# A change to a kernel

A Trainium2 kernel in raw Bass. Each change is traced through the code before it is run; then its result is given, and at the end why.

## The inputs

From the reference program:

~~~python
D_MODEL = 1024
BATCH = 1
SEQ = 512
DEPTH = 2
CHUNK = 64
N_EVEN = (DEPTH + 1) // 2
N_ODD = DEPTH // 2
RMS_EPS = 1e-6
ROPE_THETA = 10000.0
DN_HEADS = 4
DN_DK = 128
DN_DV = 128
DN_CONV = 4
DN_QK = DN_HEADS * DN_DK
DN_V = DN_HEADS * DN_DV
DIFF_HEADS = 4
DIFF_HD = 64
DIFF_QK = DIFF_HEADS * 2 * DIFF_HD
DIFF_V = DIFF_HEADS * 2 * DIFF_HD
Q_BLOCK = 128
IN0_SPLITS = (3 * DN_QK if DN_QK == DN_V else 2 * DN_QK + DN_V, DN_HEADS, DN_HEADS, DN_V, DIFF_QK, DIFF_QK, DIFF_V)
IN0_WIDTH = sum(IN0_SPLITS)
MIX0_OUT = DN_V + DIFF_V
CA_HEADS = 16
CA_HD = D_MODEL // CA_HEADS
CA_LEFT_CHUNKS = 8
REL_CLIP = 256
D_FF = 2816
FFN_CONV = 3
kernel_name = "hybrid_deltanet_diffattn_chunkband_convffn"
_drawn_inputs = setup_inputs
def setup_inputs(seed: int = 0) -> dict:
    key = jax.random.key(seed)
    ks = iter(jax.random.split(key, 40))
    def nrm(shape, scale):
        return jax.random.normal(next(ks), shape, jnp.float32) * scale
    def gain(shape):
        return 1.0 + nrm(shape, 0.02)
    dt = jnp.exp(jax.random.uniform(next(ks), (N_EVEN, DN_HEADS), jnp.float32, math.log(1e-3), math.log(1e-1)))
    return {
        "x": nrm((BATCH, SEQ, D_MODEL), 1.0),
        "even_norm_mix": gain((N_EVEN, D_MODEL)),
        "even_w_in": nrm((N_EVEN, D_MODEL, IN0_WIDTH), D_MODEL ** -0.5),
        "even_dn_conv": nrm((N_EVEN, DN_CONV, 2 * DN_QK + DN_V), DN_CONV ** -0.5),
        "even_dn_A_log": jnp.log(jax.random.uniform(next(ks), (N_EVEN, DN_HEADS), jnp.float32, 1.0, 16.0)),
        "even_dn_dt_bias": dt + jnp.log(-jnp.expm1(-dt)),
        "even_dn_norm": gain((N_EVEN, DN_DV)),
        "even_diff_lambda": nrm((N_EVEN, 4, DIFF_HD), 0.1),
        "even_diff_subln": gain((N_EVEN, 2 * DIFF_HD)),
        "even_w_out": nrm((N_EVEN, MIX0_OUT, D_MODEL), MIX0_OUT ** -0.5),
        "odd_norm_mix": gain((N_ODD, D_MODEL)),
        "odd_w_qkv": nrm((N_ODD, D_MODEL, 3 * CA_HEADS * CA_HD), D_MODEL ** -0.5),
        "odd_rel_bias": nrm((N_ODD, CA_HEADS, 2 * REL_CLIP + 1), 0.2),
        "odd_w_out": nrm((N_ODD, CA_HEADS * CA_HD, D_MODEL), (CA_HEADS * CA_HD) ** -0.5),
        "ffn_norm": gain((DEPTH, D_MODEL)),
        "ffn_w_in": nrm((DEPTH, D_MODEL, 2 * D_FF), D_MODEL ** -0.5),
        "ffn_conv_w": nrm((DEPTH, FFN_CONV, D_FF), FFN_CONV ** -0.5),
        "ffn_conv_b": nrm((DEPTH, D_FF), 0.01),
        "ffn_w_out": nrm((DEPTH, D_FF, D_MODEL), D_FF ** -0.5),
        "final_norm": gain((D_MODEL,)),
    }
def setup_inputs(seed=0):
    import zlib
    import numpy as np
    out = dict(_drawn_inputs(seed))
    spreads = {}
    factors = {'even_dn_norm': 6.875,
     'even_diff_subln': 4.756,
     'odd_norm_mix': 8.0,
     'odd_rel_bias': 3.428,
     'ffn_norm': 3.089,
     'ffn_conv_b': 8.0,
     'final_norm': 2.828}
    for name, (base, spread) in spreads.items():
        noise = np.random.default_rng([zlib.crc32(name.encode()), seed]).standard_normal(out[name].shape)
        drawn = base * np.exp(spread * noise) if base else spread * noise
        out[name] = __import__('jax').numpy.asarray(drawn.astype(out[name].dtype))
    for name, factor in factors.items():
        out[name] = (out[name] * factor).astype(out[name].dtype)
    return out
~~~

## The kernel

This version passes the check below. Parts that the changes do not touch are left out, as marked.

~~~python
import math
from contextlib import ExitStack
import numpy as np
import concourse.bass as bass
from concourse import mybir
F32 = mybir.dt.float32
R32 = mybir.dt.float32r
ALU = mybir.AluOpType
ACT = mybir.ActivationFunctionType
P = 128
S = 512
NB = S // P
D = 1024
KD = D // P
FF = 2816
JF = FF // P
HALVES = ((0, 12), (12, 10))
NH = 4
HD = 64
NPAIR = 8
EPS = 1e-6
QSCALE = HD ** -0.5
LAM_INIT = 0.8 - 0.6 * math.exp(0.0)
NEG = -1e30
REL = 256
GLEN = 640
ALPHA = 4
LINE = 40
C_Q, C_K, C_V, C_AB, C_GATE, C_FQ, C_FK, C_FV = 0, 512, 1024, 1536, 1544, 2056, 2568, 3080
PV_EVEN, PV_FFN, PV_ODD, PV_FIN, PV_DNC, PV_DNN, PV_SUB = 0, 8, 24, 32, 40, 88, 89
PV_CW = (P, 2 * P)
PV_CB = P + 66
PV_NORM = (PV_EVEN, PV_FFN, PV_ODD, PV_FFN + 8, PV_FIN)
C_ID, C_ONE, C_TRIU, C_STRICT, C_M16, C_M32, C_M64, C_M128, C_PERM = range(9)
C_COS, C_SIN, C_MASK = 9 * P, 9 * P + S, 9 * P + 2 * S
C_WIDTH = 9 * P + 3 * S
# ... lines 37 to 40 left out
    def put(n, m):
        c[:, n * P:(n + 1) * P] = m
# ... lines 43 to 57 left out
_DN = [("sq_c", 0), ("grow", 1), ("gcol", 0), ("rk", 0), ("kk", 0), ("rq", 0), ("qk", 1), ("ktok", 0), ("vtok", 1),
# ... lines 59 to 62 left out
DN_JOBS = [(f"{n}{h}", h + 2 * b) for n, b in _DN for h in (0, 1)]
DIFF_JOBS = [(f"s{j}", j % 2) for j in range(8)] + [("vt", 2)] + [(f"t{b}", 2) for b in range(4)] + [("oc", 2), ("ro", 2), ("pv", 3)] \
    + [("rot_q", 0), ("rot_k", 1)]
ODD_JOBS = [(f"s{j}", j % 2) for j in range(8)] + [("vt", 2)] + [(f"t{j}", 2) for j in range(8)] + [("pv", 3)]
XT_JOBS = [(f"x{k}", k % 4) for k in range(KD)]
NORM_JOBS = [("col", 1), ("row", 0)]
AB_JOBS = [("abT", 2), ("ab", 3)]
class Bank:
    def __init__(self):
        self.base, self.at = {}, [0] * 4
    def phase(self, name, jobs, times, lead=()):
        for j in lead:
            self.at[dict(jobs)[j]] += 1
        self.base[name] = (list(self.at), jobs)
        for _, b in jobs:
            self.at[b] += times
        for j in lead:
            self.at[dict(jobs)[j]] -= 1
    def use(self, phase, job, i):
        base, jobs = self.base[phase]
        b = dict(jobs)[job]
        mine = [n for n, bank in jobs if bank == b]
        return b, base[b] + len(mine) * i + mine.index(job)
BANK = Bank()
# ... lines 87 to 103 left out
UNIT = {}
# ... lines 105 to 108 left out
UNITS = _at
def build(nc, T, out):
    ctx = ExitStack()
    with ctx:
        def sb(name, shape, dt=F32, where=ctx):
            return where.enter_context(nc.sbuf_tensor(name, shape, dt))
        sems = {}
        def sem(name):
            if name not in sems:
                sems[name] = ctx.enter_context(nc.semaphore(name))
            return sems[name]
# ... lines 120 to 139 left out
        qs = [sb(f"qs{m}", [P, S], R32, place) for m in (0, 1)]
        kh = [sb(f"kh{m}", [P, S], R32, place) for m in (0, 1)]
        kl = [sb(f"kl{m}", [P, 32 + S], R32, place)[:, 32:] for m in (0, 1)]
        place.close()
# ... lines 144 to 150 left out
        epsc = sb("epsc", [P, 1])
        half = (slice(0, HD), slice(HD, P))
        gall = sb("gall", [P, NH, NB], F32, ctx)
        ball = sb("ball", [P, NH, NB], F32, ctx)
# ... lines 155 to 168 left out
        def cblk(n):
            return cst[:, n * P:(n + 1) * P]
        ident, ones, triu = cblk(C_ID), cblk(C_ONE), cblk(C_TRIU)
        def rows(a):
            return a.unsqueeze(1).broadcast_to([P, NB, P])
        def cols(a):
            return a.unsqueeze(2).broadcast_to([P, NB, P])
        def blk(t):
            return t.rearrange("p (b n) -> p b n", b=NB)
# ... lines 178 to 183 left out
        mix = ExitStack()
        own = ("gC", "sqq", "sqk", "qh", "kh", "decT", "decN", "qd", "qkD", "N", "A", "At", "A2", "A2t", "U")
        d = [{}, {}]
        for n in ("gC", "sqq", "sqk", "qh", "kh", "decT", "decN", "qd"):
            for h in (0, 1):
                d[h][n] = sb(f"dn_{n}{h}", [P, S], F32, mix)[:, :]
        for h, n in ((0, "qT"), (0, "kT"), (0, "vT"), (1, "qT"), (1, "kT"), (1, "vT"), (0, "gN"), (1, "gN")):
            d[h][n] = sb(f"dn_{n}{h}", [P, S], F32, mix)[:, :]
        for n in own[8:]:
            for h in (0, 1):
                d[h][n] = sb(f"dn_{n}{h}", [P, S], F32, mix)[:, :]
        gh, gc, eg, be, nr, vn, st = [], [], [], [], [], [], []
        for h in (0, 1):
            for n in ("E32", "E64"):
                d[h][n] = dx[n, h]
            for new, old in (("gbc", "decT"), ("kd", "kh"), ("kbg", "qh"), ("vb", "decN"), ("E128", "N"),
                             ("A4", "A"), ("A4t", "At"), ("A8", "A2"), ("T", "decT"), ("Y", "A2t"), ("wT", "E32"),
                             ("u", "E64"), ("sqo", "qd"), ("on", "A")):
# ... lines 202 to 219 left out
        aq = sb("aq", [P, S], F32, att)
        ak = sb("ak", [P, S], F32, att)
        qc1 = sb("qc1", [P, S], F32, att)
        av = sb("av", [P, NB, P], F32, att)
# ... lines 224 to 248 left out
        xscr = nc.dram_tensor("x_kept", (P, KD, S), F32).ap()
        grow = nc.dram_tensor("rel_bias_rows", (16, GLEN), F32).ap()
        gscr = nc.dram_tensor("rel_bias_extended", (16, P, GLEN), F32).ap()
        acc = [ctx.enter_context(nc.psum_tensor(f"acc{n}", [P, S], F32)) for n in range(4)]
        R = [ctx.enter_context(nc.psum_tensor(f"R{n}", [P, S], F32)) for n in range(4)]
        block = ctx.enter_context(nc.Block())
        def full(eng, phase, job, i):
            b, n = BANK.use(phase, job, i)
            eng.wait_ge(sem(f"R{b}_full"), n + 1)
            return R[b]
        def free(ins, phase, job, i):
            b, _ = BANK.use(phase, job, i)
            ins.then_inc(sem(f"R{b}_read"), 1)
        def read(eng, phase, job, i):
            b, n = BANK.use(phase, job, i)
            eng.wait_ge(sem(f"R{b}_read"), n + 1)
        def settled(eng, *waits):
            values = [v if isinstance(v, int) else eng.to_reg(v) for _, v in waits]
            eng.wait_ge(sem("cst_in"), 16)
            for (name, _), v in zip(waits, values):
                eng.wait_ge(sem(name), v)
        def is_full(phase, job, i):
            b, n = BANK.use(phase, job, i)
            return f"R{b}_full", n + 1
        def is_read(phase, job, i):
            b, n = BANK.use(phase, job, i)
            return f"R{b}_read", n + 1
        def dyn(t, k):
            return t[:, k, :] if isinstance(k, int) else t[:, bass.ds(k, 1), :].squeeze(1)
        ONE = KD * P
        def units_split_act(act, s, g, n=2 * ONE):
            act.wait_ge(sem(f"raw_full{s}"), 32 * (g + 1))
            if not (isinstance(g, int) and g == 0):
                act.wait_ge(sem(f"tile_full{s}"), 2 * g)
            nc.scalar.activation(wh[s][:, 0:n], raw[s][:, 0:n], ACT.Copy).then_inc(sem(f"w_head{s}"), 1)
        def units_split_dve(dve, s, g, n=2 * ONE):
            dve.wait_ge(sem(f"w_head{s}"), g + 1)
            nc.vector.tensor_tensor(wl[s][:, 0:n], raw[s][:, 0:n], wh[s][:, 0:n].bitcast(F32),
                                    ALU.subtract).then_inc(sem(f"w_tail{s}"), 1)
        def rest_split_act(act):
            nc.scalar.activation(wh[1][:, ONE:], raw[1][:, ONE:], ACT.Copy).then_inc(sem("rest_head"), 1)
        def rest_split_dve(dve, n):
            dve.wait_ge(sem("rest_head"), n + 1)
            nc.vector.tensor_tensor(wl[1][:, ONE:], raw[1][:, ONE:], wh[1][:, ONE:].bitcast(F32),
                                    ALU.subtract).then_inc(sem("rest_tail"), 1)
        @block.sync
        def _(sp):
            def load(s, g, pieces):
                if not (isinstance(g, int) and g == 0):
                    sp.wait_ge(sem(f"w_tail{s}"), g)
                for dst, src in pieces:
                    sp.dma_start(dst, src).then_inc(sem(f"raw_full{s}"), 16)
            def pair(s, w, c0, c1):
                v = raw[s][:, :].rearrange("p (t k n) -> p t k n", t=2, k=KD)
                wv = w.rearrange("(k p) n -> p k n", p=P)
                return [(v[:, 0, :, :], wv[:, :, bass.ds(c0, P)]), (v[:, 1, :, :], wv[:, :, bass.ds(c1, P)])]
            def one(s, w, c0):
                v = raw[s][:, 0:KD * P].rearrange("p (k n) -> p k n", k=KD)
                wv = w.rearrange("(k p) n -> p k n", p=P)
                return [(v[:, 0:4, :], wv[:, 0:4, bass.ds(c0, P)]), (v[:, 4:8, :], wv[:, 4:8, bass.ds(c0, P)])]
            def down(s, w, j0, count, c0):
                v = raw[s][:, 0:count * P].rearrange("p (k n) -> p k n", k=count)
                wv = w[j0 * P:(j0 + count) * P, :].rearrange("(k p) n -> p k n", p=P)
                h = count // 2
                return [(v[:, 0:h, :], wv[:, 0:h, bass.ds(c0, P)]), (v[:, h:count, :], wv[:, h:count, bass.ds(c0, P)])]
# ... lines 314 to 331 left out
            def out_proj(w, base, n):
                for i in (0, 1):
                    for s in (0, 1):
                        if (i, s) == (1, 1):
                            sp.wait_ge(sem("rest_tail"), n + 1)
                        load(s, i + base, pair(s, w, i * 512 + 256 * s, i * 512 + 256 * s + P))
            def mlp_loads(layer):
                wi, wo = T["ffn_w_in"][layer], T["ffn_w_out"][layer]
                for n, (j0, count) in enumerate(HALVES):
                    with sp.Fori(0, count // 2) as i:
                        for s in (0, 1):
                            c = i * 256 + (j0 + s) * P
                            load(s, i + UNIT[f"in{layer}{n}"], pair(s, wi, c, c + FF))
                    with sp.Fori(0, 4) as i:
                        for s in (0, 1):
                            load(s, i + UNIT[f"ff{layer}{n}"], down(s, wo, j0, count, i * 256 + s * P))
# ... lines 348 to 362 left out
        def _(pool):
            def pdma(dst, src):
                pool.dma_start(dst, src).then_inc(sem("p_in"), 16)
# ... lines 366 to 375 left out
            def sum_squares(norm):
                if norm > 1:
                    read(pool, f"norm{norm - 1}", "col", 0)
                pool.memset(ssum[:, :], 0.0).then_inc(sem("ssum"), 1)
                with pool.Fori(0, KD // 2) as i:
                    for s in (0, 1):
                        pool.wait_ge(sem("sq_full"), 2 * i + (KD * norm + s + 1))
                        pool.wait_ge(sem("ssum"), 2 * i + (9 * norm + s + 1))
                        pool.tensor_tensor(ssum[:, :], ssum[:, :], sq[s][:, :], ALU.add).then_inc(sem("ssum"), 1)
            pool.memset(ssum[:, :], 0.0).then_inc(sem("ssum"), 9)
            pool.wait_ge(sem("x_kept"), 16)
            pool.wait_ge(sem("m_tail"), KD)
            pool.dma_start(rb, T["odd_rel_bias"][0]).then_inc(sem("rb_in"), 16)
            pool.wait_ge(sem("rb_in"), 16)
            pool.tensor_copy(fx[:, 255:GLEN - 1], rb[:, 0:384]).then_inc(sem("fx"), 1)
            pool.tensor_copy(fx[:, 0:255], rb[:, 0:1].broadcast_to([16, 255])).then_inc(sem("fx"), 1)
            pool.memset(fx[:, GLEN - 1:GLEN], 0.0).then_inc(sem("fx"), 1)
            pool.wait_ge(sem("fx"), 3)
            pool.dma_start(grow, fx).then_inc(sem("fx_out"), 16)
            pool.wait_ge(sem("fx_out"), 16)
            for p in range(NH // 2):
                for h in (0, 1):
                    e = d[h]
                    pool.wait_ge(sem(f"gate_full{h}"), p + 1)
                    if p:
                        read(pool, "dn", "o1", p - 1)
                    pool.tensor_copy(e["gC"], e["gN"]).then_inc(sem(f"gC_full{h}"), 1)
                for h in (0, 1):
                    pool.wait_ge(sem(f"eT{h}"), p + 1)
                    pool.tensor_tensor(blk(d[h]["decT"]), blk(d[h]["decT"]), rows(triu), ALU.mult)\
                        .then_inc(sem(f"decT{h}"), 1)
                    pool.wait_ge(sem(f"eN{h}"), p + 1)
                    pool.tensor_tensor(blk(d[h]["decN"]), blk(d[h]["decN"]), rows(cblk(C_STRICT)), ALU.mult)\
                        .then_inc(sem(f"decN{h}"), 1)
                for h in (0, 1):
                    e = d[h]
                    pool.wait_ge(sem(f"N{h}"), p + 1)
                    pool.tensor_tensor(blk(e["A"]), blk(e["N"]), rows(cblk(C_M16)), ALU.mult).then_inc(sem(f"A_E{h}"), 1)
                for h in (0, 1):
                    e = d[h]
                    read(pool, "dn", f"rq{h}", p)
                    read(pool, "dn", f"grow{h}", p)
                    pool.tensor_tensor(e["qd"], e["qd"], e["qh"], ALU.mult).then_inc(sem(f"qd{h}"), 1)
                for h in (0, 1):
                    e = d[h]
                    for n, m in (("E32", C_M32), ("E64", C_M64), ("E128", C_M128)):
                        if n == "E128":
                            pool.wait_ge(sem(f"A_E{h}"), 4 * p + 3)
                        pool.tensor_tensor(blk(e[n]), blk(e["N"]), rows(cblk(m)), ALU.mult)\
                            .then_inc(sem(f"A_E{h}"), 1)
            def key_tails(n):
                for m in (0, 1):
                    pool.wait_ge(sem("k_head"), 2 * n + (m + 1))
                    if m:
                        pool.wait_ge(sem("k_tail"), 2 * n + 1)
                    pool.tensor_tensor(kl[m][half[m], :], ak[half[m], :], kh[m][half[m], :].bitcast(F32),
                                       ALU.subtract).then_inc(sem("k_tail"), 1)
                pool.wait_ge(sem("k_tail"), 2 * n + 2)
            def clear_tails(n):
                for m in (0, 1):
                    pool.memset(kl[m][half[1 - m], :].bitcast(F32), 0.0).then_inc(sem("kl_zero"), 1)
                    pool.wait_ge(sem("kl_zero"), n + m + 1)
            pool.wait_ge(sem("conv"), 12 * NH)
            pool.wait_ge(sem("A_E1"), 4 * (NH // 2))
            clear_tails(0)
            with pool.Fori(0, NH) as i:
                for n in (0, 1):
                    pool.wait_ge(sem("acc_free0"), 2 * i + (2 * UNIT["diff"] + n + 1))
                    pool.tensor_tensor(qc[n][:, :], qr[n][:, :], cst[:, C_COS:C_COS + S], ALU.mult)\
                        .then_inc(sem("qc_full"), 1)
                pool.wait_ge(sem("qc_full"), 2 * i + 2)
                key_tails(i)
            pool.wait_ge(sem("oc_tail"), NH)
            for k in range(0, KD, 2):
                pool.dma_start(x[:, k:k + 2, :], xscr[:, k:k + 2, :]).then_inc(sem("x_back"), 16)
            sum_squares(1)
            for h in range(16):
                pool.dma_start(gscr[h, :, :], grow[h:h + 1, :].broadcast_to([P, GLEN])).then_inc(sem("bias_rows"), 16)
                pool.wait_ge(sem("bias_rows"), 16 * h + 16)
            sum_squares(2)
            def load_bias(m, head):
                row = gscr[bass.ds(head, 1), :, :]
                for p0, p1, n in ((0, 64, 448), (64, P, S)):
                    src = bass.AP(tensor=row.tensor, offset=row.offset + (127 + p0 * (GLEN - 1)),
                                  ap=[[GLEN - 1, p1 - p0], [1, n]])
                    pool.dma_start(gb[m][p0:p1, 0:n], src).then_inc(sem(f"gb_full{m}"), 16)
            for m in (0, 1):
                pool.memset(gb[m][0:64, 448:S], NEG).then_inc(sem("gb_mask"), 1)
                load_bias(m, m)
                pool.wait_ge(sem(f"mconv{m}"), 2 * JF // 2)
            pool.wait_ge(sem("gb_mask"), 2)
            clear_tails(2)
            key_tails(NH)
            with pool.Fori(1, NPAIR) as i:
                for m in (0, 1):
                    read(pool, "odd", f"s{4 * m + 3}", i - 1)
                    load_bias(m, 2 * i + m)
                key_tails(i + NH)
            sum_squares(3)
            sum_squares(4)
        @block.tensor
        def _(pe):
            def job(phase, name, i, first=True):
                b, n = BANK.use(phase, name, i)
                if not (isinstance(n, int) and n == 0):
                    pe.wait_ge(sem(f"R{b}_read"), n)
                return R[b]
            def done(ins, phase, name, i):
                b, _ = BANK.use(phase, name, i)
                ins.then_inc(sem(f"R{b}_full"), 1)
            def mm3(o, ah_, al_, bh_, bl_, first, last):
                nc.tensor.matmul(o, ah_, bh_, start=first, stop=False)
                nc.tensor.matmul(o, ah_, bl_, start=False, stop=False)
                return nc.tensor.matmul(o, al_, bh_, start=False, stop=last)
            def begin(s, g):
                pe.wait_ge(sem(f"w_tail{s}"), g + 1)
                if not (isinstance(g, int) and g == 0):
                    pe.wait_ge(sem(f"acc_free{s}"), 2 * g)
# ... lines 494 to 509 left out
            def both(a, b):
                yield from a
                yield from b
            def run(gen, n=1000):
                for _ in range(n):
                    if next(gen, 0) == 0:
                        return
            def token_sums(r, c0, squares):
                for b in range(NB):
                    last = nc.tensor.matmul(r[:, c0 + b:c0 + b + 1], squares[:, b * P:(b + 1) * P], ones[:, 0:1],
                                            start=True, stop=True)
                return last
            def norm_sums(n):
                pe.wait_ge(sem("ssum"), 9 * n + 9)
                r = job(f"norm{n}", "col", 0)
                done(token_sums(r, 0, ssum), f"norm{n}", "col", 0)
            def norm_rows(n):
                pe.wait_ge(sem("diag"), n + 1)
                r = job(f"norm{n}", "row", 0)
                done(nc.tensor.matmul(r[:, :], ones, sq[0][:, :], start=True, stop=True), f"norm{n}", "row", 0)
# ... lines 530 to 544 left out
            def ab_features():
                pe.wait_ge(sem("ab_split"), 1)
                r = job("ab", "abT", 0)
                for k in range(KD):
                    last = mm3(r[0:8, :], abh[:, k, :], abl[:, k, :], mh[:, k, :], ml[:, k, :], k == 0, k == KD - 1)
                done(last, "ab", "abT", 0)
            def ab_tokens():
                read(pe, "ab", "abT", 0)
                r = job("ab", "ab", 0)
                for b in range(NB):
                    last = nc.tensor.transpose(r[:, b * 8:b * 8 + 8], abs_[:, b * P:(b + 1) * P], cst[0:8, 0:8])
                done(last, "ab", "ab", 0)
            def dn_units(g):
                return both(features(0, g, (mh, ml)), features(1, g, (mh, ml)))
            def dn_pair(p, fill):
                def each(name, h, a, b, tr=False):
                    r = job("dn", f"{name}{h}", p)
                    for n in range(NB):
                        t = slice(n * P, (n + 1) * P)
                        lhs = a if a is ones else a[:, t]
                        if tr:
                            last = nc.tensor.transpose(r[:, t], lhs, ident)
                        else:
                            last = nc.tensor.matmul(r[:, t], lhs, triu if b is triu else b[:, t], start=True, stop=True)
                    done(last, "dn", f"{name}{h}", p)
                def step(name, a, b, reads=(), need=()):
                    for h in (0, 1):
                        for s_, v_ in need:
                            pe.wait_ge(sem(f"{s_}{h}"), v_)
                        for n in reads:
                            read(pe, "dn", f"{n}{h}", p)
                        e = d[h]
                        each(name, h, e[a] if a else ones, triu if b == "triu" else e[b] if b else None, tr=b is None)
                    run(fill, 2)
                def spread(name, src, need):
                    for h in (0, 1):
                        pe.wait_ge(sem(f"{need}{h}"), p + 1)
                        r = job("dn", f"{name}{h}", p)
                        done(nc.tensor.matmul(r[:, :], ones, d[h][src], start=True, stop=True), "dn", f"{name}{h}", p)
                    run(fill, 2)
# ... lines 585 to 596 left out
                spread("rk", "sqk", "dk")
                step("kk", "kh", "kh", ["rk"])
                spread("rq", "sqq", "dq")
                step("qk", "kh", "qh", ["rq"])
                step("ktok", "kh", None)
                step("vtok", "vT", None)
                step("At", "A", None, need=[("A_E", 4 * p + 1)])
# ... lines 604 to 632 left out
                        run(fill, 2)
                    for h in (0, 1):
                        e = d[h]
                        if b:
                            read(pe, "dn", f"ws{b}{h}", p)
                        else:
                            pe.wait_ge(sem(f"vn{h}"), p + 1)
                        if b < NB - 1:
                            r = job("dn", f"kv{b}{h}", p)
                            done(nc.tensor.matmul(r[:, 0:P], e["kd"][:, t], vn[h][:, :], start=True, stop=True),
                                 "dn", f"kv{b}{h}", p)
                        if b == 0:
                            o.append(job("dn", f"o{h}", p))
                            pe.wait_ge(sem(f"qd{h}"), p + 1)
                            read(pe, "dn", f"qk{h}", p)
                        last = nc.tensor.matmul(o[h][:, t], vn[h][:, :], e["qkD"][:, t], start=(b == 0), stop=True)
                        if b == NB - 1:
                            done(last, "dn", f"o{h}", p)
                        else:
                            last.then_inc(sem(f"o_step{h}"), 1)
                    run(fill, 2)
                run(fill)
                for h in (0, 1):
                    pe.wait_ge(sem(f"sqo_dn{h}"), p + 1)
                    r = job("dn", f"oc{h}", p)
                    done(token_sums(r, 0, d[h]["sqo"]), "dn", f"oc{h}", p)
                spread("ro", "sqo", "do")
            def rope_products(i):
                for n, nm_ in enumerate(("rot_q", "rot_k")):
                    pe.wait_ge(sem("acc_free0"), 2 * i + (2 * UNIT["diff"] + n + 3))
                    r = job("diff", nm_, i)
                    done(nc.tensor.matmul(r[:, :], cblk(C_PERM), qr[n][:, :], start=True, stop=True),
                         "diff", nm_, i)
            def attention(ph, i, fill, more=True):
                diff = ph == "diff"
                items = [(m, b) for b in range(NB) for m in (0, 1)] if diff else \
                    [(m, b) for m in (0, 1) for b in range(NB)]
                trs = [b for b in range(NB)] if diff else list(range(8))
                o = None
                per = 4 if diff else 8
                for t in range(8 + 4):
                    if t < 8:
                        m, b = items[t]
                        r = job(ph, f"s{t}", i)
                        if b == 0:
                            n = i if diff else i + NH
                            if m == 0:
                                pe.wait_ge(sem("kl_zero"), 2 if diff else 4)
                            for name in ("q_tail", "k_copy", "k_tail"):
                                pe.wait_ge(sem(name), 2 * n + (m + 1))
                        w = slice(0, (b + 1) * P)
                        nc.tensor.matmul(r[:, w], qs[m][:, b * P:(b + 1) * P], kh[m][:, w], start=True, stop=False)
                        done(nc.tensor.matmul(r[:, w], qs[m][:, b * P:(b + 1) * P], kl[m][:, w], start=False,
                                              stop=True), ph, f"s{t}", i)
                    if t == 1:
                        pe.wait_ge(sem("acc_free1"), 2 * i + (2 * UNIT[ph] + 2))
                        r = job(ph, "vt", i)
                        for b in range(NB):
                            last = nc.tensor.transpose(r[:, b * P:(b + 1) * P], vf[:, b * P:(b + 1) * P], ident)
                        done(last, ph, "vt", i)
                    run(fill, 2 if t < 8 else 1)
                    z = (t - 3) // 2 if diff and (t - 3) % 2 == 0 else t - 2 if not diff else -1
                    if 0 <= z < per:
                        b = z if diff else items[z][1]
                        pe.wait_ge(sem("pn_" + ph), per * i + z + 1)
                        r = job(ph, f"t{z}", i)
                        for k in range(b + 1):
                            last = nc.tensor.transpose(r[:, k * P:(k + 1) * P], pn[z % 2][:, k * P:(k + 1) * P], ident)
                        done(last, ph, f"t{z}", i)
                    y = (t - 4) // 2 if diff and (t - 4) % 2 == 0 else t - 3 if not diff else -1
                    if 0 <= y < per:
                        b = y if diff else items[y][1]
                        if o is None:
                            o = job(ph, "pv", i)
                        read(pe, ph, f"t{y}", i)
                        if diff:
                            dst, vc = o[:, b * P:(b + 1) * P], slice(0, P)
                        else:
                            m = items[y][0]
                            dst, vc = o[HD * m:HD * m + HD, b * P:(b + 1) * P], slice(HD * m, HD * m + HD)
                        for k in range(b + 1):
                            last = nc.tensor.matmul(dst, av[:, k, vc], pT[y % 2][:, k * P:(k + 1) * P],
                                                    start=(k == 0), stop=(k == b))
                        if y == per - 1:
                            done(last, ph, "pv", i)
                        else:
                            last.then_inc(sem("pv_" + ph), 1)
                    if t == 9 and diff and more:
                        rope_products(i)
                run(fill)
                if diff:
                    pe.wait_ge(sem("sqo_diff"), i + 1)
                    r = job(ph, "oc", i)
                    done(token_sums(r, 0, osd), ph, "oc", i)
                    pe.wait_ge(sem("do_diff"), i + 1)
                    r = job(ph, "ro", i)
                    done(nc.tensor.matmul(r[:, :], ones, osd[:, :], start=True, stop=True), ph, "ro", i)
            def attn_units(g):
                return both(features(0, g, (mh, ml)), features(1, g, (mh, ml), tiles=1))
# ... lines 732 to 773 left out
                    def products(g, src=None):
                        for s in (0, 1):
                            run(features(s, g, (ah, al), tiles=1, kn=count, srcwait=src))
# ... lines 777 to 793 left out
            def heads_wait(k):
                pe.wait_ge(sem("oc_tail" if k < NH else "o_tail"), k % NH + 1)
# ... lines 796 to 806 left out
            def pairs_wait(k):
                read(pe, "odd", "pv", k)
# ... lines 809 to 819 left out
        def _(act):
            A = nc.scalar.activation
            def x_tile(norm, k, s):
                g = pv[:, bass.ds(k + PV_NORM[norm], 1)]
                if norm < 4:
                    A(dyn(mh, k), dyn(x, k), ACT.Copy, scale=g).then_inc(sem("m_head"), 1)
                settled(act, ("ssum", k + max(9 * norm, 1)))
                A(sq[s][:, :], dyn(x, k), ACT.Square).then_inc(sem("sq_full"), 1)
                if norm == 4:
                    settled(act, ("sq_full", k + (KD * norm + 1)))
                    A(dyn(x, k), dyn(x, k), ACT.Copy, scale=g).then_inc(sem("x_gain"), 1)
            def norm_roots(n):
                if n:
                    act.wait_ge(sem("rstd"), n)
                r = full(act, f"norm{n}", "col", 0)
                free(A(sdc[:, :], r[:, 0:NB], ACT.Sqrt, bias=epsc[:, :], scale=1.0 / D), f"norm{n}", "col", 0)
            def adma(dst, src):
                act.dma_start(dst, src).then_inc(sem("pa_in"), 16)
            def rows_in(src, r0):
                adma(prow[r0:r0 + src.shape[0], 0, :], src)
            v = "(k p) -> k p"
            rows_in(T["even_norm_mix"][0].rearrange(v, p=P), PV_EVEN)
            for l in (0, 1):
                rows_in(T["ffn_norm"][l].rearrange(v, p=P), PV_FFN + 8 * l)
            rows_in(T["odd_norm_mix"][0].rearrange(v, p=P), PV_ODD)
            rows_in(T["final_norm"].rearrange(v, p=P), PV_FIN)
            rows_in(T["even_dn_conv"][0].rearrange("t (k p) -> (t k) p", p=P), PV_DNC)
            rows_in(T["even_dn_norm"], PV_DNN)
            rows_in(T["even_diff_subln"], PV_SUB)
            act.dma_start(abw[:, :, :], T["even_w_in"][0].rearrange("(k p) n -> p k n", p=P)[:, :, C_AB:C_AB + 8])\
                .then_inc(sem("abw_in"), 16)
            for b in range(NB):
                act.wait_ge(sem(f"x_in{b}"), 16)
                A(xsq[:, b, :], xin[:, b, :], ACT.Square, accum_out=ss0[:, b:b + 1]).then_inc(sem("sq_full"), 2)
            act.wait_ge(sem("zeros"), 3)
            act.wait_ge(sem("sq_full"), 2 * NB)
            A(sdc[:, :], ss0[:, :], ACT.Sqrt, bias=epsc[:, :], scale=1.0 / D).then_inc(sem("root0"), 1)
            units_split_act(act, 0, 0)
            act.wait_ge(sem("pv_copied"), 1)
            for k in range(KD):
                read(act, "xt", f"x{k}", 0)
                A(mh[:, k, :], xs[:, k, :], ACT.Copy, scale=pv[:, k:k + 1]).then_inc(sem("m_head"), 1)
            units_split_act(act, 1, 0)
            act.wait_ge(sem("abw_in"), 16)
            A(abh[:, :, :], abw[:, :, :], ACT.Copy).then_inc(sem("ab_head"), 1)
            def silu(i, c, dst):
                act.wait_ge(sem("conv"), 12 * i + (4 * c + 4))
                A(dst, cta[(3 * i + c) % 2][:, :], ACT.Silu).then_inc(sem("silu"), 1)
            def dn_evac(i, g):
                h, p = i % 2, i // 2
                e = d[h]
                yield silu(i, 0, e["qT"])
                silu(i, 1, e["kT"])
                act.wait_ge(sem("silu"), 3 * i + 2)
                if p:
                    full(act, "dn", f"rq{h}", p - 1)
                for n, src in (("sqq", "qT"), ("sqk", "kT")):
                    A(e[n], e[src], ACT.Square).then_inc(sem(f"{n}{h}"), 1)
                yield
                yield units_split_act(act, 0, g + 1)
                yield silu(i, 2, e["vT"])
                act.wait_ge(sem("acc_free1"), 2 * g + 2)
                A(e["gN"], e["gN"], ACT.Silu).then_inc(sem(f"gate_full{h}"), 1)
                yield
                yield units_split_act(act, 1, g + 1, ONE if i == NH - 1 else 2 * ONE)
            def stack(ph, i):
                n = i if ph == "diff" else i + NH
                for m in (0, 1):
                    own, other = half[m], half[1 - m]
                    if ph == "diff":
                        act.wait_ge(sem("roped"), 2 * i + 2)
                    else:
                        act.wait_ge(sem("acc_free0"), 2 * i + (2 * UNIT["odd"] + 2))
                    A(qs[m][own, :], aq[own, :], ACT.Copy).then_inc(sem("q_head"), 1)
                    A(kh[m][own, :], ak[own, :], ACT.Copy).then_inc(sem("k_head"), 1)
                    A(kh[m][other, :], ak[own, :], ACT.Copy).then_inc(sem("k_copy"), 1)
            def feat_evac(ph, i, g):
                yield
                yield units_split_act(act, 0, g + 1)
                if ph == "odd":
                    yield stack(ph, i)
                yield
                yield units_split_act(act, 1, g + 1, ONE)
            def chained(*gens):
                for g in gens:
                    yield from g
            def copy_out(name, dst, p):
                for h in (0, 1):
                    r = full(act, "dn", f"{name}{h}", p)
                    free(A(d[h][dst], r[:, :], ACT.Copy), "dn", f"{name}{h}", p)
            def dn_pair(p, evac):
                for h in (0, 1):
                    r = full(act, "dn", f"sq_c{h}", p)
                    free(A(nr[h][:, 0:2, :], r[:, 0:2 * NB].rearrange("p (a b) -> p a b", a=2), ACT.Sqrt,
                           bias=epsc[:, :]), "dn", f"sq_c{h}", p)
                for h in (0, 1):
                    e = d[h]
                    act.wait_ge(sem(f"gc{h}"), p + 1)
                    A(eg[h][:, :], gc[h][:, :], ACT.Exp).then_inc(sem(f"eg{h}"), 1)
                    r = full(act, "dn", f"grow{h}", p)
                    act.wait_ge(sem(f"dm{h}"), p + 1)
                    free(A(e["qd"], r[:, :], ACT.Exp), "dn", f"grow{h}", p)
                    A(e["decN"], e["decN"], ACT.Exp, scale=-1.0).then_inc(sem(f"eN{h}"), 1)
                    A(e["decT"], e["decT"], ACT.Exp).then_inc(sem(f"eT{h}"), 1)
                copy_out("At", "At", p)
                copy_out("A2", "A2", p)
                next(evac, 0)
                copy_out("A4", "A4", p)
                next(evac, 0)
                next(evac, 0)
                copy_out("A8", "A8", p)
                copy_out("T16", "T", p)
                next(evac, 0)
                copy_out("T32", "T", p)
                next(evac, 0)
                next(evac, 0)
                copy_out("T64", "T", p)
                for _ in range(3):
                    next(evac, 0)
                copy_out("wT", "wT", p)
                next(evac, 0)
                for h in (0, 1):
                    r = full(act, "dn", f"o{h}", p)
                    A(d[h]["sqo"], r[:, :], ACT.Square).then_inc(sem(f"sqo_dn{h}"), 1)
# ... lines 944 to 962 left out
            def attention(ph, i, o0, evac, more=True):
# ... lines 964 to 967 left out
                for t in range(8 + 4):
# ... lines 969 to 977 left out
                    if t == 1:
                        r = full(act, ph, "vt", i)
                        free(A(av[:, :, :], blk(r[:, :]), ACT.Copy), ph, "vt", i)
                    z = (t - 3) // 2 if diff and (t - 3) % 2 == 0 else t - 2 if not diff else -1
                    if 0 <= z < per:
                        b = z if diff else items[z][1]
                        pv_wait(ph, i, z, per)
                        r = full(act, ph, f"t{z}", i)
                        free(A(pT[z % 2][:, 0:(b + 1) * P], r[:, 0:(b + 1) * P], ACT.Copy), ph, f"t{z}", i)
                    if t == 0 and diff:
                        read(act, "dn", "o1", 1)
                        A(dyn(oh, i), dyn(om, i), ACT.Copy).then_inc(sem("oc_head"), 1)
                    if t == 8:
                        next(evac, 0)
# ... lines 992 to 994 left out
                if diff:
# ... lines 996 to 1003 left out
                    settled(act, is_full(ph, "ro", i))
                    free(A(osd[:, :], R[2][:, :], ACT.Copy, scale=sub8[:, :]), ph, "ro", i)
                    settled(act, is_read(ph, "pv", i))
                    A(dyn(oh, i + o0), osb[:, :], ACT.Copy).then_inc(sem("o_head"), 1)
                else:
                    settled(act, is_full(ph, "pv", i))
                    A(dyn(oh, i + o0), R[3][:, :], ACT.Copy).then_inc(sem("o_head"), 1)
                next(evac, 0)
                next(evac, 0)
            def pv_wait(ph, i, z, per):
                if z >= 2:
                    act.wait_ge(sem("pv_" + ph), (per - 1) * i + z - 1)
                elif z == 1:
                    if not (isinstance(i, int) and i == 0):
                        b, n = BANK.use(ph, "pv", i)
                        act.wait_ge(sem(f"R{b}_full"), n)
# ... lines 1020 to 1023 left out
            def out_proj(base, norm):
                with act.Fori(0, 2) as i:
                    for s in (0, 1):
                        units_split_act(act, s, i + (base + 1))
                        for t in (0, 1):
                            settled(act, (f"acc_free{s}", 2 * i + (2 * base + t + 1)))
                            x_tile(norm, 4 * i + (2 * s + t), t)
            def mlp(layer, norm_after, last):
                for n, (j0, count) in enumerate(HALVES):
                    g0 = UNIT[f"in{layer}{n}"]
                    base = 11 * layer + 6 * n
                    with act.Fori(0, count // 2) as i:
                        for s in (0, 1):
# ... lines 1037 to 1043 left out
                            settled(act, ("prod", 2 * i + (2 * base + s + 1)))
                            A(dyn(ah, 2 * i + s), pd[s][:, :], ACT.Copy).then_inc(sem("a_head"), 1)
                            units_split_act(act, s, i + (g0 + 1))
                    g0 = UNIT[f"ff{layer}{n}"]
                    def x_tiles(i, g, split):
                        for s in (0, 1):
                            if n == 1:
                                settled(act, (f"acc_free{s}", 2 * g + 2))
                                x_tile(norm_after, 2 * i + s, s)
                            if split:
                                units_split_act(act, s, g + 1)
# ... lines 1055 to 1073 left out
        def _(dve):
            V = nc.vector
# ... lines 1076 to 1089 left out
            def x_tail(norm, k):
                dve.wait_ge(sem("m_head"), k + (KD * norm + 1))
                V.scalar_tensor_tensor(out=dyn(ml, k), in0=dyn(x if norm else xs, k), scalar=pv[:, bass.ds(k + PV_NORM[norm], 1)],
                                       in1=dyn(mh, k).bitcast(F32), op0=ALU.mult, op1=ALU.subtract)\
                    .then_inc(sem("m_tail"), 1)
# ... lines 1095 to 1136 left out
            def dn_evac(i, g):
                h, p = i % 2, i // 2
                yield conv(i, 0, 0, 2 * g + 1, 0)
                yield conv(i, 1, 0, 2 * g + 2, 4)
                yield units_split_dve(dve, 0, g + 1)
                yield conv(i, 2, 1, 2 * g + 1, 8)
                dve.wait_ge(sem("tile_full1"), 2 * g + 2)
                if p:
                    dve.wait_ge(sem(f"gC_full{h}"), p)
                V.tensor_tensor(d[h]["gN"], acc[3][:, :], rstd[:, :], ALU.mult).then_inc(sem("acc_free1"), 1)
                yield
                yield units_split_dve(dve, 1, g + 1, ONE if i == NH - 1 else 2 * ONE)
            def query_tails(ph, i):
                n = i if ph == "diff" else i + NH
                for m in (0, 1):
                    dve.wait_ge(sem("q_head"), 2 * n + (m + 1))
                    V.tensor_tensor(qs[m][half[1 - m], :], aq[half[m], :], qs[m][half[m], :].bitcast(F32),
                                    ALU.subtract).then_inc(sem("q_tail"), 1)
            def att_evac(ph, i, g):
                diff = ph == "diff"
# ... lines 1157 to 1163 left out
                else:
# ... lines 1165 to 1168 left out
                    dve.wait_ge(sem("tile_full0"), 2 * g + 2)
                    V.tensor_tensor(ak[:, :], acc[1][:, :], rstd[:, :], ALU.mult).then_inc(sem("acc_free0"), 1)
                yield
                yield units_split_dve(dve, 0, g + 1)
# ... lines 1173 to 1181 left out
            def rope(i):
                for n, (name, dst) in enumerate((("rot_q", aq), ("rot_k", ak))):
                    b, u = BANK.use("diff", name, i - 1)
                    dve.wait_ge(sem(f"R{b}_full"), u + 1)
                    V.tensor_tensor(dst[:, :], R[b][:, :], cst[:, C_SIN:C_SIN + S], ALU.mult)\
                        .then_inc(sem(f"R{b}_read"), 1)
                    dve.wait_ge(sem(f"R{b}_read"), u + 1)
                    dve.wait_ge(sem("qc_full"), 2 * i + n + 1)
                    V.tensor_tensor(dst[:, :], dst[:, :], qc[n][:, :], ALU.add).then_inc(sem("roped"), 1)
            def dn_pair(p, evac):
                def own(ins, name, n):
                    ins.then_inc(sem(name), 1)
                    dve.wait_ge(sem(name), n)
                def beta(h):
                    return ball[:, 2 * p + h, :]
# ... lines 1197 to 1200 left out
                for h in (0, 1):
                    e = d[h]
                    read(dve, "dn", f"sq_c{h}", p)
                    own(V.reciprocal(nr[h][:, 2:4, :], nr[h][:, 0:2, :]), f"inv{h}", p + 1)
                    V.tensor_tensor(blk(e["sqk"]), rows(ident), cols(nr[h][:, 3, :]), ALU.mult)\
                        .then_inc(sem(f"dk{h}"), 1)
                for h in (0, 1):
# ... lines 1208 to 1210 left out
                    read(dve, "dn", f"gcol{h}", p)
                    own(V.tensor_tensor(gc[h][:, 2 * NB:], gc[h][:, NB:2 * NB], gc[h][:, 0:NB], ALU.subtract),
                        f"gc{h}", p + 1)
                    r = full(dve, "dn", f"grow{h}", p)
                    own(V.tensor_tensor(blk(e["decT"]), blk(r[:, :]), cols(gc[h][:, 0:NB]), ALU.subtract),
                        f"diffs{h}", 2 * p + 1)
                    own(V.tensor_scalar(e["decN"], e["decT"], 0.0, None, ALU.max), f"diffs{h}", 2 * p + 2)
                    V.tensor_scalar(e["decT"], e["decT"], 0.0, None, ALU.min).then_inc(sem(f"dm{h}"), 1)
                for h in (0, 1):
                    e = d[h]
                    r = full(dve, "dn", f"rk{h}", p)
                    free(V.tensor_tensor(e["kh"], r[:, :], e["kT"], ALU.mult), "dn", f"rk{h}", p)
                    V.tensor_tensor(blk(e["sqq"]), rows(ident), cols(nr[h][:, 2, :]), ALU.mult)\
                        .then_inc(sem(f"dq{h}"), 1)
                for h in (0, 1):
# ... lines 1226 to 1229 left out
                    dve.wait_ge(sem(f"decN{h}"), p + 1)
                    own(V.tensor_tensor(e["N"], e["N"], e["decN"], ALU.mult), f"N{h}", p + 1)
                for h in (0, 1):
                    e = d[h]
# ... lines 1234 to 1256 left out
                def copy(name, dst):
                    for h in (0, 1):
                        r = full(dve, "dn", f"{name}{h}", p)
                        free(V.tensor_copy(d[h][dst], r[:, :]), "dn", f"{name}{h}", p)
                def update(name, op, before=None):
                    for h in (0, 1):
                        r = full(dve, "dn", f"{name}{h}", p)
                        if before:
                            read(dve, "dn", f"{before}{h}", p)
                        else:
                            dve.wait_ge(sem(f"U0{h}"), p + 1)
                        free(V.tensor_tensor(d[h]["U"], d[h]["U"], r[:, :], op), "dn", f"{name}{h}", p)
# ... lines 1269 to 1314 left out
                for h in (0, 1):
                    e = d[h]
                    read(dve, "dn", f"oc{h}", p)
                    own(V.reciprocal(nr[h][:, 5, :], nr[h][:, 4, :]), f"inv_o{h}", p + 1)
                    V.tensor_tensor(blk(e["sqo"]), rows(ident), cols(nr[h][:, 5, :]), ALU.mult)\
                        .then_inc(sem(f"do{h}"), 1)
# ... lines 1321 to 1332 left out
            def chained(*gens):
                for g in gens:
                    yield from g
# ... lines 1336 to 1343 left out
            def chain(ins):
                n_step[0] += 1
                ins.then_inc(step, 1)
                dve.wait_ge(step, n_step[0])
# ... lines 1348 to 1508 left out
                    def x_tiles(i, g, split):
                        for s in (0, 1):
                            k = 2 * i + s
                            dve.wait_ge(sem(f"tile_full{s}"), 2 * g + 2)
                            V.tensor_tensor(dyn(x, k), dyn(x, k), acc[2 * s][:, :], ALU.add)\
                                .then_inc(sem(f"acc_free{s}"), 2)
                            if n == 1 and norm_after < 4:
                                x_tail(norm_after, k)
                            if split:
                                units_split_dve(dve, s, g + 1)
# ... lines 1519 to 1545 left out
_INS = ["x", "even_norm_mix", "even_w_in", "even_dn_conv", "even_dn_A_log", "even_dn_dt_bias", "even_dn_norm",
        "even_diff_lambda", "even_diff_subln", "even_w_out", "odd_norm_mix", "odd_w_qkv", "odd_rel_bias",
        "odd_w_out", "ffn_norm", "ffn_w_in", "ffn_conv_w", "ffn_conv_b", "ffn_w_out", "final_norm"]
def kernel(**inputs):
# ... lines 1550 to 1557 left out
    for name, a in given.items():
        arrays[f"in_{name}"] = a
        aps[name] = nc.dram_tensor(f"in_{name}", a.shape, _mybir.dt.from_np(a.dtype), kind="ExternalInput").ap()
    out = nc.dram_tensor("out_0", (S, D), _mybir.dt.float32, kind="ExternalOutput").ap()
# ... lines 1562 to 1565 left out
~~~

## The check

Each version is built for the chip and then run in the instruction-level simulator with its race detector on. The run must end, and the outputs must be finite and agree with the reference within bounds. A version can fail by a data race, a semaphore race, a deadlock, NaN or inf, wrong values, a read of memory that it has not written, or a refusal by the build. The simulator fills memory that was never written with NaN and refuses most reads of bytes that still belong to an earlier tile.

## Change 1, to the kernel above

~~~diff
--- before.py
+++ after.py
@@ -430,6 +430,7 @@
                         pool.wait_ge(sem("k_tail"), 2 * n + 1)
                     pool.tensor_tensor(kl[m][half[m], :], ak[half[m], :], kh[m][half[m], :].bitcast(F32),
                                        ALU.subtract).then_inc(sem("k_tail"), 1)
+                    pool.dma_start(kh[m][half[1 - m], :], kh[m][half[m], :]).then_inc(sem(f"k_copy{m}"), 16)
                 pool.wait_ge(sem("k_tail"), 2 * n + 2)
             def clear_tails(n):
                 for m in (0, 1):
@@ -678,8 +679,9 @@
                             n = i if diff else i + NH
                             if m == 0:
                                 pe.wait_ge(sem("kl_zero"), 2 if diff else 4)
-                            for name in ("q_tail", "k_copy", "k_tail"):
+                            for name in ("q_tail", "k_tail"):
                                 pe.wait_ge(sem(name), 2 * n + (m + 1))
+                            pe.wait_ge(sem(f"k_copy{m}"), 16 * (n + 1))
                         w = slice(0, (b + 1) * P)
                         nc.tensor.matmul(r[:, w], qs[m][:, b * P:(b + 1) * P], kh[m][:, w], start=True, stop=False)
                         done(nc.tensor.matmul(r[:, w], qs[m][:, b * P:(b + 1) * P], kl[m][:, w], start=False,
@@ -885,14 +887,13 @@
             def stack(ph, i):
                 n = i if ph == "diff" else i + NH
                 for m in (0, 1):
-                    own, other = half[m], half[1 - m]
+                    own = half[m]
                     if ph == "diff":
                         act.wait_ge(sem("roped"), 2 * i + 2)
                     else:
                         act.wait_ge(sem("acc_free0"), 2 * i + (2 * UNIT["odd"] + 2))
                     A(qs[m][own, :], aq[own, :], ACT.Copy).then_inc(sem("q_head"), 1)
                     A(kh[m][own, :], ak[own, :], ACT.Copy).then_inc(sem("k_head"), 1)
-                    A(kh[m][other, :], ak[own, :], ACT.Copy).then_inc(sem("k_copy"), 1)
             def feat_evac(ph, i, g):
                 yield
                 yield units_split_act(act, 0, g + 1)
~~~

### Trace

1. The hunks, in order.
 - Pool `key_tails`: adds `pool.dma_start(kh[m][half[1 - m], :], kh[m][half[m], :])`, 64 partitions × 512 R32 on each side, incrementing new semaphores `k_copy0`/`k_copy1` by 16.
 - PE `attention`: drops the wait on `k_copy`, adds `pe.wait_ge(sem(f"k_copy{m}"), 16 * (n + 1))`.
 - ACT `stack`: drops `other` and the copy of `ak[own]` into `kh[m][other]` that incremented `k_copy`.

2. Is the DMA legal? Source and destination are two partition halves of one [128, 512] SBUF tensor, disjoint, with unit step and 2048 bytes per row. The partition comes from dim 0 on both sides, and PSUM is not involved. The Trainium skill says that a float32r destination always casts and that a casting DMA must come from GpSimd; the issuer is `pool`, so the engine is right. About 64 rows give far fewer descriptors than any stated limit.

3. Does the source hold rounded data at issue? ACT writes `kh[m][own, :]` and increments `k_head`. For n=0, m=0 the pool waits `k_head >= 1`; m=1 waits 2; n=5 waits 11 and 12; n=11 waits 23 and 24. The wait stands before the subtract, and the DMA is issued after it on the same sequencer. The DMA reads `kh`, not the subtract's result, so it needs nothing from `kl`. The source is `kh` already rounded from `ak[own]`, and the removed line rounded the same `ak[own]`; a second rounding leaves the value alone. Values agree.

4. Do the counts meet? DMAs per m: one for each `key_tails` call. The calls are i=0..3, then `NH`=4, then i=1..7 giving 5..11, twelve in all. After call n, `k_copy{m}` is 16(n+1): 16 at n=0, 96 at n=5, 192 at n=11. PE uses `n = i if diff else i + NH`, the same n, and waits at `b == 0` for each m. In diff, items t=0 and t=1 are (0,0) and (1,0); in odd, t=0 and t=4. Every wait precedes that m's first score matmul.

5. Could two DMAs on one semaphore overlap, so that partial increments satisfy a wait? The Trainium skill warns of this for DMAs in flight together. DMA n+1 on `k_copy{m}` follows `k_head >= 2(n+1)+m+1`, which ACT gives only after overwriting `kh[m][own]`. That overwrite must already follow PE's scores of trip n, since those matmuls read the same rows, and PE waited the full 16(n+1) before them. So DMA n has landed before DMA n+1 is issued. Separate names for m=0 and m=1 keep the two DMAs of one trip apart. The lines that put ACT behind the scores are partly left out (attention), but that duty is borne by the unchanged `k_head` copy.

6. Can the DMA overwrite `kh[m][other]` while PE still reads it? Each matmul reads all 128 rows of `kh[m][:, w]`, both halves. ACT's unchanged write to the own half is therefore ordered after those matmuls, and the DMA after that write through `k_head`. Can ACT overwrite the DMA's source too early? The chain in step 5 has the DMA complete before PE's scores, hence before ACT's next write. Both directions close.

7. On the first trip and after the MLP, the bytes at `kh` may belong to overlapping buffers. ACT's own-half write covers the same columns as the DMA, and previous buffers shown there are [P, S] wide; `k_head` carries the order to the pool.

8. What did the old `k_copy` wait carry besides its rows? `kh` own arrives through `k_tail`, whose pool subtract waited `k_head`. `qs` own arrives through `q_tail`, whose DVE op waited `q_head`. `kl` arrives through `k_tail` and `kl_zero`. As to `ak`, ACT now reads it once per m instead of twice, so no reader is added; the remaining read ends at `k_head`, before `k_tail`.

9. Does the wait close a cycle? The pool issues without waiting for the DMA; in `key_tails` it waits for `k_head` and `k_tail` only, neither needing PE's scores of the same trip. The later `load_bias` waits for `s` reads of trip i−1, whose DMA was already issued. No cycle appears. A remaining wait on plain `k_copy` would hang, but none is printed; att_evac and parts of attention are left out, so that cannot be settled there.

10. Weighing: no printed fault remains. The riskiest new access is the DMA write of `kh[m][half[1 - m], :]`, closed before use by `pe.wait_ge(sem(f"k_copy{m}"), 16 * (n + 1))` and against the previous trip by `k_head`. The forecast is a pass, with the unseen waits as the residual risk.

Verdict before the run: it passes the check (chance of passing: 83 in 100).

### Result

The version passed the check. It also gave the right result on a Trainium2 chip.

## Why change 1 passed

A near version was refused by the build:

~~~text
ValueError: only gpsimd can initiate dmas that cast (dtypes that differ, or float32r to float32r), but attempted to cast in_=AP(tensor=SBTensorHandle(name='kh0', shape=VecI64([128, 512]), dtype=dt.float32r, base_partition=0, manual_sbuf_range=None, manual_base_name=None, donated_from=None), offset=0, ap=[[512, 64], [1, 512]], const_val=None, runtime_checks=(), dep_tracking_offset=None) to out=AP(tensor=SBTensorHandle(name='kh0', shape=VecI64([128, 512]), dtype=dt.float32r, base_partition=0, manual_sbuf_range=None, manual_base_name=None, donated_from=None), offset=32768, ap=[[512, 64], [1, 512]], const_val=None, runtime_checks=(), dep_tracking_offset=None)
[cut]
~~~

From that version to this one:

~~~diff
--- before.py
+++ after.py
@@ -431,4 +431,5 @@
                     pool.tensor_tensor(kl[m][half[m], :], ak[half[m], :], kh[m][half[m], :].bitcast(F32),
                                        ALU.subtract).then_inc(sem("k_tail"), 1)
+                    pool.dma_start(kh[m][half[1 - m], :], kh[m][half[m], :]).then_inc(sem(f"k_copy{m}"), 16)
                 pool.wait_ge(sem("k_tail"), 2 * n + 2)
             def clear_tails(n):
@@ -681,5 +682,5 @@
                             for name in ("q_tail", "k_tail"):
                                 pe.wait_ge(sem(name), 2 * n + (m + 1))
-                            pe.wait_ge(sem("k_copy"), 32 * n + 16 * (m + 1))
+                            pe.wait_ge(sem(f"k_copy{m}"), 16 * (n + 1))
                         w = slice(0, (b + 1) * P)
                         nc.tensor.matmul(r[:, w], qs[m][:, b * P:(b + 1) * P], kh[m][:, w], start=True, stop=False)
@@ -887,5 +888,5 @@
                 n = i if ph == "diff" else i + NH
                 for m in (0, 1):
-                    own, other = half[m], half[1 - m]
+                    own = half[m]
                     if ph == "diff":
                         act.wait_ge(sem("roped"), 2 * i + 2)
@@ -894,6 +895,4 @@
                     A(qs[m][own, :], aq[own, :], ACT.Copy).then_inc(sem("q_head"), 1)
                     A(kh[m][own, :], ak[own, :], ACT.Copy).then_inc(sem("k_head"), 1)
-                    act.wait_ge(sem("k_head"), 2 * n + (m + 1))
-                    act.dma_start(kh[m][other, :], kh[m][own, :]).then_inc(sem("k_copy"), 16)
             def feat_evac(ph, i, g):
                 yield
~~~

The copy could most easily have broken in its issuer. `kh0` is `dt.float32r` on both sides. The near version's message says "only gpsimd can initiate dmas that cast (dtypes that differ, or float32r to float32r)", and the Trainium skill's page on DMA agrees. The near version issued `act.dma_start(kh[m][other, :], kh[m][own, :])` and the build refused it. Here the same copy is `pool.dma_start(kh[m][half[1 - m], :], kh[m][half[m], :])`. That move alone answers the message.

It sits behind `pool.wait_ge(sem("k_head"), 2 * n + (m + 1))`, so ACT's rounded source is complete when the DMA is issued. The reader waits `pe.wait_ge(sem(f"k_copy{m}"), 16 * (n + 1))`, up to 192 at n=11.

The second risk is the count. The near version put both copies of a trip on one `k_copy`, waited for as `32 * n + 16 * (m + 1)`. By the skill, two DMAs in flight on one semaphore can fill each other's count. It never got past the build, so that fault is not run. The name per m removes it within a trip. Across trips the DMA must land before PE's scores, and ACT's next write to the same rows must follow those scores; lines of that second order are left out.

The trace in hindsight. The forecast was right. Step 2 decided legality: R32 on both sides and `pool` as issuer. Step 4's counts recompute: twelve DMAs for each m, with 16, 96 and 192 at n=0, 5 and 11, and step 3's `k_head` values of 11, 12, 23 and 24 are right. 

Steps 5 and 6 rest on left-out attention lines for ACT's write following PE's scores. Step 7 leans on a guess about earlier owners of the space ("previous buffers shown there are [P, S] wide"). Step 9 left open a remaining wait on plain `k_copy`. The completed run settles step 9's doubt, and it found no race at the places of steps 5 to 7.

To carry over. When a copy by a compute engine becomes a DMA between float32r tiles, check that gpsimd issues it, that it waits for the source's writer, and that copies which may be in flight together, where each is waited for by itself, count on separate semaphores.
